# Post-norm and squares reworked onto PSUM scratch, with matmul and scratch banks kept apart from the GLA output projection onward

A Trainium2 kernel in Tile, reviewed for correctness before it was run.

## The reference

~~~python
import math
import jax, jax.numpy as jnp
from jax import lax
import numpy as np
D_MODEL = 1024
BATCH = 1
SEQ = 512
DEPTH = 2
DEC_BATCH = 8
DEC_SEQ = 4
PAST_LEN = 4096
PAGE_SIZE = 128
N_MIXERS = 2
N_GLA_LAYERS = (DEPTH + 1) // 2
N_S5_LAYERS = DEPTH // 2
GLA_HEADS = 4
GLA_DK = D_MODEL // 2 // GLA_HEADS
GLA_DV = D_MODEL // GLA_HEADS
GLA_QK = GLA_HEADS * GLA_DK
GLA_V = GLA_HEADS * GLA_DV
GLA_GATE_RANK = 16
GLA_GATE_TAU = 16.0
GLA_CHUNK = 64
GLA_IN = 2 * GLA_QK + 2 * GLA_V + GLA_GATE_RANK
S5_GROUP = 16
S5_GROUPS = D_MODEL // S5_GROUP
S5_STATE = 64
D_FF = 4 * D_MODEL
EPS = 1e-6
kernel_name = "gla_s5_interleaved_decoder_step"
def _rmsnorm(x, g):
    xf = x.astype(jnp.float32)
    y = xf * lax.rsqrt(jnp.mean(xf * xf, axis=-1, keepdims=True) + EPS)
    return (y * g.astype(jnp.float32)).astype(x.dtype)
def _gla_chunked(q, k, v, g, h0):
    b_, l_ = q.shape[0], q.shape[1]
    c = math.gcd(l_, GLA_CHUNK)
    n = l_ // c
    def chunks(t):
        return t.astype(jnp.float32).reshape(b_, n, c, GLA_HEADS, t.shape[-1]).transpose(1, 0, 3, 2, 4)
    q, k, v, g = chunks(q), chunks(k), chunks(v), chunks(g)
    bcum = jnp.cumsum(g, axis=3)
    b_last = bcum[..., -1:, :]
    b_ref = bcum[..., c // 2:c // 2 + 1, :]
    q_in = q * jnp.exp(bcum - b_ref)
    k_in = k * jnp.exp(b_ref - bcum)
    mask = jnp.tril(jnp.ones((c, c), dtype=bool))
    att = jnp.where(mask, jnp.einsum('nbhtk,nbhsk->nbhts', q_in, k_in), 0.0)
    o_intra = jnp.einsum('nbhts,nbhsv->nbhtv', att, v)
    u = jnp.einsum('nbhsk,nbhsv->nbhkv', k * jnp.exp(b_last - bcum), v)
    decay = jnp.exp(b_last[..., 0, :])
    def step(h, inp):
        d, uu = inp
        return d[..., None] * h + uu, h
    h_final, h_prev = lax.scan(step, h0.astype(jnp.float32), (decay, u))
    o_inter = jnp.einsum('nbhtk,nbhkv->nbhtv', q * jnp.exp(bcum), h_prev)
    o = (o_intra + o_inter).transpose(1, 0, 3, 2, 4).reshape(b_, l_, GLA_HEADS, GLA_DV)
    return o, h_final
def _gla_mixer(xn, h0, w_in, w_gate_up, b_gate, g_head, w_out):
    b_, l_, _ = xn.shape
    proj = xn @ w_in
    q, k, v, r, gl = jnp.split(proj, [GLA_QK, 2 * GLA_QK, 2 * GLA_QK + GLA_V, 2 * GLA_QK + 2 * GLA_V], axis=-1)
    gk = jax.nn.log_sigmoid((gl @ w_gate_up + b_gate).astype(jnp.float32)) / GLA_GATE_TAU
    q = q.reshape(b_, l_, GLA_HEADS, GLA_DK) * (GLA_DK ** -0.5)
    k = k.reshape(b_, l_, GLA_HEADS, GLA_DK)
    v = v.reshape(b_, l_, GLA_HEADS, GLA_DV)
    gk = gk.reshape(b_, l_, GLA_HEADS, GLA_DK)
    o, h = _gla_chunked(q, k, v, gk, h0)
    o = _rmsnorm(o, g_head.reshape(GLA_HEADS, GLA_DV)).reshape(b_, l_, GLA_V).astype(xn.dtype)
    o = o * jax.nn.silu(r)
    return o @ w_out, h.astype(h0.dtype)
def _s5_mixer(xn, h0_re, h0_im, w_in, a_re, a_im, log_step, b_re, b_im, c_re, c_im, d_skip, w_glu_a, w_glu_b):
    b_, l_, _ = xn.shape
    u = (xn @ w_in).astype(jnp.float32)
    ug = u.reshape(b_, l_, S5_GROUPS, S5_GROUP)
    ar, ai = a_re.astype(jnp.float32), a_im.astype(jnp.float32)
    dt = jnp.exp(log_step.astype(jnp.float32))[:, None]
    mag = jnp.exp(ar * dt)
    lam_re, lam_im = mag * jnp.cos(ai * dt), mag * jnp.sin(ai * dt)
    nr, ni = lam_re - 1.0, lam_im
    den = ar * ar + ai * ai
    z_re = (nr * ar + ni * ai) / den
    z_im = (ni * ar - nr * ai) / den
    br, bi = b_re.astype(jnp.float32), b_im.astype(jnp.float32)
    bb_re = z_re[..., None] * br - z_im[..., None] * bi
    bb_im = z_re[..., None] * bi + z_im[..., None] * br
    bu_re = jnp.einsum('blgc,gpc->lbgp', ug, bb_re)
    bu_im = jnp.einsum('blgc,gpc->lbgp', ug, bb_im)
    h0r, h0i = h0_re.astype(jnp.float32), h0_im.astype(jnp.float32)
    bu_re = bu_re.at[0].add(lam_re * h0r - lam_im * h0i)
    bu_im = bu_im.at[0].add(lam_re * h0i + lam_im * h0r)
    lam_re_t = jnp.broadcast_to(lam_re, (l_, 1, S5_GROUPS, S5_STATE))
    lam_im_t = jnp.broadcast_to(lam_im, (l_, 1, S5_GROUPS, S5_STATE))
    def combine(e1, e2):
        a1r, a1i, b1r, b1i = e1
        a2r, a2i, b2r, b2i = e2
        return (a1r * a2r - a1i * a2i,
                a1r * a2i + a1i * a2r,
                a2r * b1r - a2i * b1i + b2r,
                a2r * b1i + a2i * b1r + b2i)
    _, _, h_re, h_im = lax.associative_scan(combine, (lam_re_t, lam_im_t, bu_re, bu_im), axis=0)
    y = (jnp.einsum('lbgp,gcp->blgc', h_re, c_re.astype(jnp.float32))
         - jnp.einsum('lbgp,gcp->blgc', h_im, c_im.astype(jnp.float32))).reshape(b_, l_, D_MODEL)
    y = y + d_skip.astype(jnp.float32) * u
    z = jax.nn.gelu(y).astype(xn.dtype)
    out = (z @ w_glu_a) * jax.nn.sigmoid(z @ w_glu_b)
    return out, h_re[-1].astype(h0_re.dtype), h_im[-1].astype(h0_im.dtype)
def _trunk(x, gla_h0, s5_h0_re, s5_h0_im, prm):
    gla_states, s5_re, s5_im = [], [], []
    for i in range(DEPTH):
        j = i // N_MIXERS
        h = _rmsnorm(x, prm['g_pre_mix'][i])
        if i % N_MIXERS == 0:
            m, st = _gla_mixer(h, gla_h0[j], prm['gla_w_in'][j], prm['gla_w_gate_up'][j], prm['gla_b_gate'][j],
                               prm['gla_g_head'][j], prm['gla_w_out'][j])
            gla_states.append(st)
        else:
            m, sr, si = _s5_mixer(h, s5_h0_re[j], s5_h0_im[j], prm['s5_w_in'][j], prm['s5_a_re'][j], prm['s5_a_im'][j],
                                  prm['s5_log_step'][j], prm['s5_b_re'][j], prm['s5_b_im'][j], prm['s5_c_re'][j],
                                  prm['s5_c_im'][j], prm['s5_d'][j], prm['s5_w_glu_a'][j], prm['s5_w_glu_b'][j])
            s5_re.append(sr)
            s5_im.append(si)
        x = x + _rmsnorm(m, prm['g_post_mix'][i])
        h = _rmsnorm(x, prm['g_pre_mlp'][i])
        f = jnp.square(jax.nn.relu(h @ prm['w_up'][i])) @ prm['w_down'][i]
        x = x + _rmsnorm(f, prm['g_post_mlp'][i])
    return x, jnp.stack(gla_states), jnp.stack(s5_re), jnp.stack(s5_im)
def setup_inputs(seed: int = 0) -> dict:
    key = jax.random.key(seed)
    ks = jax.random.split(key, 32)
    nrm = lambda k, shape, s: jax.random.normal(k, shape, jnp.float32) * s
    n_idx = jnp.arange(S5_STATE, dtype=jnp.float32)
    return {
        'x_prompt': nrm(ks[0], (BATCH, SEQ, D_MODEL), 1.0),
        'x_sample': nrm(ks[1], (DEC_BATCH, DEC_SEQ, D_MODEL), 1.0),
        'state_gla': nrm(ks[2], (N_GLA_LAYERS, DEC_BATCH, GLA_HEADS, GLA_DK, GLA_DV), 0.5),
        'state_s5_re': nrm(ks[3], (N_S5_LAYERS, DEC_BATCH, S5_GROUPS, S5_STATE), 0.1),
        'state_s5_im': nrm(ks[4], (N_S5_LAYERS, DEC_BATCH, S5_GROUPS, S5_STATE), 0.1),
        'g_pre_mix': 1.0 + nrm(ks[5], (DEPTH, D_MODEL), 0.02),
        'g_post_mix': 1.0 + nrm(ks[6], (DEPTH, D_MODEL), 0.02),
        'g_pre_mlp': 1.0 + nrm(ks[7], (DEPTH, D_MODEL), 0.02),
        'g_post_mlp': 1.0 + nrm(ks[8], (DEPTH, D_MODEL), 0.02),
        'w_up': nrm(ks[9], (DEPTH, D_MODEL, D_FF), D_MODEL ** -0.5),
        'w_down': nrm(ks[10], (DEPTH, D_FF, D_MODEL), D_FF ** -0.5),
        'gla_w_in': nrm(ks[11], (N_GLA_LAYERS, D_MODEL, GLA_IN), D_MODEL ** -0.5),
        'gla_w_gate_up': nrm(ks[12], (N_GLA_LAYERS, GLA_GATE_RANK, GLA_QK), GLA_GATE_RANK ** -0.5),
        'gla_b_gate': nrm(ks[13], (N_GLA_LAYERS, GLA_QK), 0.1),
        'gla_g_head': 1.0 + nrm(ks[14], (N_GLA_LAYERS, GLA_V), 0.02),
        'gla_w_out': nrm(ks[15], (N_GLA_LAYERS, GLA_V, D_MODEL), GLA_V ** -0.5),
        's5_w_in': nrm(ks[16], (N_S5_LAYERS, D_MODEL, D_MODEL), D_MODEL ** -0.5),
        's5_a_re': -0.5 + nrm(ks[17], (N_S5_LAYERS, S5_GROUPS, S5_STATE), 0.01),
        's5_a_im': jnp.pi * n_idx + nrm(ks[18], (N_S5_LAYERS, S5_GROUPS, S5_STATE), 0.01),
        's5_log_step': jax.random.uniform(ks[19], (N_S5_LAYERS, S5_GROUPS), jnp.float32, math.log(1e-3), math.log(1e-1)),
        's5_b_re': nrm(ks[20], (N_S5_LAYERS, S5_GROUPS, S5_STATE, S5_GROUP), (2 * S5_GROUP) ** -0.5),
        's5_b_im': nrm(ks[21], (N_S5_LAYERS, S5_GROUPS, S5_STATE, S5_GROUP), (2 * S5_GROUP) ** -0.5),
        's5_c_re': nrm(ks[22], (N_S5_LAYERS, S5_GROUPS, S5_GROUP, S5_STATE), S5_STATE ** -0.5),
        's5_c_im': nrm(ks[23], (N_S5_LAYERS, S5_GROUPS, S5_GROUP, S5_STATE), S5_STATE ** -0.5),
        's5_d': nrm(ks[24], (N_S5_LAYERS, D_MODEL), 1.0),
        's5_w_glu_a': nrm(ks[25], (N_S5_LAYERS, D_MODEL, D_MODEL), D_MODEL ** -0.5),
        's5_w_glu_b': nrm(ks[26], (N_S5_LAYERS, D_MODEL, D_MODEL), D_MODEL ** -0.5),
    }
def reference(x_prompt, x_sample, state_gla, state_s5_re, state_s5_im, g_pre_mix, g_post_mix, g_pre_mlp, g_post_mlp,
              w_up, w_down, gla_w_in, gla_w_gate_up, gla_b_gate, gla_g_head, gla_w_out, s5_w_in, s5_a_re, s5_a_im,
              s5_log_step, s5_b_re, s5_b_im, s5_c_re, s5_c_im, s5_d, s5_w_glu_a, s5_w_glu_b):
    prm = {
        'g_pre_mix': g_pre_mix, 'g_post_mix': g_post_mix, 'g_pre_mlp': g_pre_mlp, 'g_post_mlp': g_post_mlp,
        'w_up': w_up, 'w_down': w_down,
        'gla_w_in': gla_w_in, 'gla_w_gate_up': gla_w_gate_up, 'gla_b_gate': gla_b_gate,
        'gla_g_head': gla_g_head, 'gla_w_out': gla_w_out,
        's5_w_in': s5_w_in, 's5_a_re': s5_a_re, 's5_a_im': s5_a_im, 's5_log_step': s5_log_step,
        's5_b_re': s5_b_re, 's5_b_im': s5_b_im, 's5_c_re': s5_c_re, 's5_c_im': s5_c_im, 's5_d': s5_d,
        's5_w_glu_a': s5_w_glu_a, 's5_w_glu_b': s5_w_glu_b,
    }
    b_p = x_prompt.shape[0]
    gla0 = jnp.zeros((N_GLA_LAYERS, b_p, GLA_HEADS, GLA_DK, GLA_DV), x_prompt.dtype)
    s50 = jnp.zeros((N_S5_LAYERS, b_p, S5_GROUPS, S5_STATE), x_prompt.dtype)
    y_prompt, gla_prompt, s5_re_prompt, s5_im_prompt = _trunk(x_prompt, gla0, s50, s50, prm)
    y_sample, gla_sample, s5_re_sample, s5_im_sample = _trunk(x_sample, state_gla, state_s5_re, state_s5_im, prm)
    return (y_prompt, y_sample, gla_prompt, gla_sample, s5_re_prompt, s5_im_prompt, s5_re_sample, s5_im_sample)
_drawn_inputs = setup_inputs
def setup_inputs(seed=0):
    import zlib
    import numpy as np
    out = dict(_drawn_inputs(seed))
    spreads = {}
    factors = {'g_post_mix': 2.937,
     'g_pre_mlp': 3.235,
     'g_post_mlp': 10.748,
     'gla_g_head': 3.673,
     's5_a_re': 66.626,
     's5_c_re': 2.795,
     's5_c_im': 2.749}
    for name, (base, spread) in spreads.items():
        noise = np.random.default_rng([zlib.crc32(name.encode()), seed]).standard_normal(out[name].shape)
        drawn = base * np.exp(spread * noise) if base else spread * noise
        out[name] = __import__('jax').numpy.asarray(drawn.astype(out[name].dtype))
    for name, factor in factors.items():
        out[name] = (out[name] * factor).astype(out[name].dtype)
    return out
~~~

## The kernel before

This version passed the check below.

Parts that the change does not touch are left out, as marked.

~~~python
from collections import defaultdict
from contextlib import ExitStack
import numpy as np
import concourse.bass as bass
import concourse.tile as tile
from concourse import mybir
F32 = mybir.dt.float32
F32R = mybir.dt.float32r
I32 = mybir.dt.int32
AF = mybir.ActivationFunctionType
OP = mybir.AluOpType
PSUM = bass.MemoryType.PSUM
DRAM = bass.MemoryType.DRAM
D = 1024
KD = D // 128
NS, NP = 32, 512
NT = NS + NP
HALF = [(0, 288), (288, 544)]
NH, DV = 4, 256
EPS = 1e-6
MAGIC = 12582912.0
C_ID, C_ONE, C_TRI, C_END = 0, 128, 256, 384
V_PRE, V_POST, V_MPRE, V_MPOST, V_HEAD, V_GATE, V_EPS, V_END = 0, 16, 32, 48, 64, 72, 76, 77
RING, RAW, LEAD = 5, 3, 9
QUAD = [(i, h) for h in (0, 1) for i in range(4)]
BIG = [(i, h) for h in (0, 1) for i in range(8)]
WID = 5
S5IN = [(i, h) for h in (0, 1) for i in range(WID)] + [(i, h) for i in range(WID, 8) for h in (0, 1)]
Q, B = (4, QUAD), (8, BIG)
MLP = [B, Q, Q] + [Q, Q, Q, Q] * 2 + [Q, Q, B]
PLAN = [Q] * 6 + [B] + MLP + [(8, S5IN)] + [Q, Q, B] + MLP
EXTRA_FROM = (6, 6 + len(MLP), 8 + len(MLP))
def f32(ap):
    return ap.bitcast(F32)
SL = (4,6)
POSTV = 1
BEATS = {5:(-2,),6:(-1,),7:(),8:(0,1),9:(2,),10:(3,),11:(4,),12:(5,),13:(6,),14:(7,),15:(8,)}
ZB = 7
MODE = 1
LAG = 3
FB = 20
OS = (1,2)
LT = 1
DD = (4,3)
DK = (0,0)
PK = (0,1)
PV = (2,3,4,5,6,7)
PO = ((2,3),(3,4),(4,5),(0,2),(5,7),(7,8))
HL = (0,0)
NW = 3
NQ = 2
LH = 5
PG = ("00","11","10")
GA = (2, (4, 11), 9, ((5, 8, 9, 10), (11, 12, 13, 14)), 6, 4)
HS = 1
XD = (1,5)
L9 = 0
NZ = 2
LW = {1:7,6:8,7:9,8:10,9:11,10:12,11:13,12:14,13:15}
PL = 0
class Builder:
    def __init__(self, tc, io):
        self.tc, self.nc, self.io = tc, tc.nc, io
        self.jobs = 0
        self.after = defaultdict(list)
        self.before_evac = defaultdict(list)
        self.hold, self.held = set(), []
        self.n_tiles = io["w"].shape[0]
        self.raw, self.wh, self.wl = {}, {}, {}
        self.is_cast, self.late = set(), []
        self.tile0 = 0
        self.plan()
        self.dve_ks = 1
        self.bg = []
        self.dve_win = None
        self.part = {}
    def load_raw(self, t):
        if t < self.n_tiles:
            r = self.p_raw.tile([128, KD, 128], F32, tag="raw", name="raw")
            self.nc.sync.dma_start(r, self.io["w"][t].rearrange("p (k m) -> p k m", k=KD))
            self.raw[t] = r
    def split_w(self, t, part=None, cast_only=False):
        if part is None:
            self.split_w(t, 0)
            self.split_w(t, 1)
            return
        nc = self.nc
        r = self.raw[t]
        if part == 0 and (t, 0) not in self.is_cast:
            pool = self.p_x if self.in_x[t] else self.p_w
            self.wh[t] = pool.tile([128, KD, 128], F32R, tag="wh", name="wh")
            self.wl[t] = pool.tile([128, KD, 128], F32R, tag="wl", name="wl")
        h, l = self.wh[t], self.wl[t]
        d = self.dve_ks if self.dve_win is None else self.dve_win
        a, b, c = part * 4, part * 4 + d, part * 4 + 4
        if (t, part) not in self.is_cast:
            nc.scalar.activation(h[:, a:c], r[:, a:c], AF.Copy)
        if cast_only:
            self.is_cast.add((t, part))
            return
        if b > a:
            nc.vector.tensor_sub(l[:, a:b], r[:, a:b], f32(h[:, a:b]))
        if c > b:
            nc.gpsimd.tensor_sub(l[:, b:c], r[:, b:c], f32(h[:, b:c]))
        if part:
            del self.raw[t]
            self.load_raw(t + RAW)
    def plan(self):
        first, last, self.in_x = {}, {}, {}
        j = t = 0
        opened = 0
        ready = {}
        for b, (n, order) in enumerate(PLAN):
            if b in EXTRA_FROM:
                opened = j
            for i, _ in order:
                first.setdefault(t + i, j)
                last[t + i] = j
                j += 1
            for i in range(n):
                self.in_x[t + i] = order is BIG and i >= 4
                ready[t + i] = opened if self.in_x[t + i] else 0
            t += n
        assert t == self.n_tiles
        slots = {False: [0] * RING, True: [0] * 4}
        self.split_at = defaultdict(list)
        at = 0
        for t in range(self.n_tiles):
            free = slots[self.in_x[t]]
            soon = free.pop(0) + 1
            if t > 3:
                soon = max(soon, ready[t], first[t] - LEAD)
                at = max(soon, min(at + 2, first[t] - 5))
                assert at < first[t], t
                self.split_at[at].append((t, 0))
                self.split_at[min(at + 1, first[t] - 1)].append((t, 1))
            free.append(last[t])
        self.wjob = 0
        self.block = 0
        self.flat = [(b, h) for b, (_, order) in enumerate(PLAN) for _, h in order]
    def bank(self, name):
        self.n_banks += 1
        if not self.apart and self.n_banks % 2:
            return self.held_bank()
        return self.p_ps.tile([128, 512], F32, tag="bank", name=name)
    def held_bank(self):
        return self.p_held.tile([128, 512], F32, tag="held", name="held")
    def job(self, t, hf, hi, lo, evac):
        c0, c1 = HALF[hf]
        n = c1 - c0
        for u in self.split_at.pop(self.wjob, []):
            self.split_w(*u)
        self.wjob += 1
        if (t, hf) not in self.part:
            self.part[t, hf] = [self.held_bank() if self.apart else self.bank("mm"), 0]
        self.advance(t, hf, hi, lo, KD)
        ps, _ = self.part.pop((t, hf))
        self.finish(ps[:, :n], evac)
    def advance(self, t, hf, hi, lo, k1, free=False):
        c0, c1 = HALF[hf]
        if (t, hf) not in self.part:
            self.part[t, hf] = [self.bank("mm") if free else self.held_bank(), 0]
        ps, k0 = self.part[t, hf]
        wh, wl = self.wh[t], self.wl[t]
        for k in range(k0, k1):
            for i, (a, b) in enumerate(((wh, hi), (wh, lo), (wl, hi))):
                self.nc.tensor.matmul(ps[:, :c1 - c0], a[:, k], b[:, k, c0:c1],
                                      start=(k == 0 and i == 0), stop=(k == KD - 1 and i == 2))
        self.part[t, hf][1] = max(k0, k1)
    def open_banks(self, ctx):
        self.p_ps, self.p_held = (ctx.enter_context(self.tc.tile_pool(name=n, bufs=4, space=PSUM)) for n in ("ps", "held"))
        self.apart, self.n_banks = False, 0
    def run_block(self, hi, lo, evac, between=None):
        n, order = PLAN[self.block]
        self.block += 1
        t = self.tile0
        self.tile0 += n
        for k, (i, hf) in enumerate(order):
            if between and k == len(order) // 2:
                between()
            self.job(t + i, hf, hi, lo, lambda ps, i=i, hf=hf: evac(i, hf, ps))
        for i in range(n):
            del self.wh[t + i], self.wl[t + i]
    def finish(self, ps, evac):
        j = self.jobs
        if self.bg:
            for u in self.split_at.get(self.wjob, []):
                self.split_w(*u, cast_only=True)
        if j in self.hold:
            self.held.append((ps, evac))
        else:
            for f in self.before_evac.pop(j, []):
                f()
            for p, e in self.held:
                e(p)
            self.held.clear()
            evac(ps)
        for f in self.after.pop(j, []):
            f()
        if self.bg:
            for f in self.bg.pop(0):
                f()
        for f in self.late:
            f()
        self.late.clear()
        self.jobs += 1
    def defer(self, n, f):
        self.after[self.jobs + n].append(f)
    def col_sums(self, s, n):
        ps = self.bank("sums")
        self.nc.tensor.matmul(ps[:, :n], self.cst[:, C_ONE:C_ONE + 128], s, start=True, stop=True)
        return ps[:, :n]
    def rsqrt(self, ps, n, scale, out):
        nc = self.nc
        y = self.p_t.tile([128, 288], F32, tag="ny", name="ny", bufs=1)
        a = self.p_t.tile([128, 288], F32, tag="na", name="na", bufs=1)
        v, y, a = out, y[:, :n], a[:, :n]
        nc.scalar.activation(y, ps, AF.Abs_reciprocal_sqrt, scale=scale, bias=self.vec[:, V_EPS:V_EPS + 1])
        nc.scalar.activation(v, ps, AF.Copy, scale=scale, bias=EPS)
        nc.vector.tensor_mul(a, y, y)
        nc.vector.scalar_tensor_tensor(a, a, -0.5, v, op0=OP.mult, op1=OP.mult)
        nc.vector.scalar_tensor_tensor(out, a, 1.5, y, op0=OP.add, op1=OP.mult)
    def square_into(self, s, src, n, first, eng=None, later=False):
        nc = self.nc
        if first:
            nc.scalar.activation(s, src, AF.Square)
            return
        q = self.p_t.tile([128, 288], F32, tag="sq", name="sq", bufs=5)
        nc.scalar.activation(q[:, :n], src, AF.Square)
        add = lambda: (eng or nc.gpsimd).tensor_tensor(s, s, q[:, :n], op=OP.add)
        if later:
            self.defer(1, add)
        else:
            add()
    def pre_hi(self, hf, k, g, on_dve=False, later=False, squares=None):
        nc = self.nc
        c0, c1 = HALF[hf]
        n = c1 - c0
        x = self.X[:, k, c0:c1]
        gk = self.vec[:, g + k:g + k + 1]
        if on_dve:
            nc.vector.tensor_scalar(self.xh[:, k, c0:c1], x, gk, None, op0=OP.mult)
        else:
            nc.scalar.activation(self.xh[:, k, c0:c1], x, AF.Copy, scale=gk)
        if squares is None:
            self.square_into(self.S2[hf][:, :n], x, n, k == 0, None, later)
        else:
            q = self.p_t.tile([128, 288], F32, tag="sq", name="sq", bufs=5)[:, :n]
            nc.scalar.activation(q, x, AF.Square)
            squares.append(q)
    def pre_lo(self, hf, k, g):
        c0, c1 = HALF[hf]
        self.nc.vector.scalar_tensor_tensor(self.xl[:, k, c0:c1], self.X[:, k, c0:c1], self.vec[:, g + k:g + k + 1],
                                            f32(self.xh[:, k, c0:c1]), op0=OP.mult, op1=OP.subtract)
    def pre_scale(self, hf, sums=None):
        c0, c1 = HALF[hf]
        n = c1 - c0
        if sums is None:
            sums = self.col_sums(self.S2[hf][:, :n], n)
        self.rsqrt(sums, n, 1.0 / D, self.rs[hf][:, :n])
    def post(self, hf, g_post, g_pre, sink=None):
        nc = self.nc
        c0, c1 = HALF[hf]
        n = c1 - c0
        R = {}
        def start():
            r = self.p_t.tile([128, 288], F32, tag="rp", name="rp", bufs=1)
            self.rsqrt(self.col_sums(self.S1[hf][:, :n], n), n, 1.0 / D, r[:, :n])
            R["r"] = r
        def step(ks):
            new = [k for k in ks if k < KD]
            xs, ms = ([t[:, k, c0:c1] for k in new] for t in (self.X, self.acc))
            for k, m in zip(new, ms):
                gk = self.vec[:, g_post + k:g_post + k + 1]
                nc.vector.scalar_tensor_tensor(m, m, gk, R["r"][:, :n], op0=OP.mult, op1=OP.mult)
            for x, m in zip(xs, ms):
                nc.vector.tensor_add(x, x, m)
            if g_pre is not None and ks[0]:
                self.pre_lo(hf, ks[0] - 1, g_pre)
            for k in new:
                if g_pre is not None:
                    self.pre_hi(hf, k, g_pre, hf == 0, True)
                if sink:
                    sink(hf, k)
            if g_pre is not None:
                for k in ks[1:]:
                    self.pre_lo(hf, k - 1, g_pre)
        at = self.wjob - 1
        blk = self.flat[at][0]
        nxt = [j for j in range(at, len(self.flat)) if self.flat[j][0] > blk and self.flat[j][1] == hf]
        gap = nxt[0] - at if nxt else 4
        lead = 1
        self.defer(lead, start)
        self.defer(0, lambda: setattr(self, "dve_win", DK[hf]))
        if hf:
            self.defer(8, lambda: setattr(self, "dve_win", None))
        slots = min(gap - 1 - lead, SL[hf])
        ks = list(range(KD + 1))
        for i in range(slots):
            part = ks[i * 9 // slots:(i + 1) * 9 // slots]
            self.defer(lead + i, lambda part=part: step(part))
        if g_pre is not None:
            late = HL[hf]
            self.hold.update(range(self.jobs + gap, self.jobs + gap + late))
            self.before_evac[self.jobs + gap + late].append(lambda: self.pre_scale(hf))
    def mlp(self, g_post, g_next, sink=None, after_first=None, before_last=None):
        nc = self.nc
        hh = self.p_p.tile([128, KD, NT], F32R, tag="Hh", name="hh")
        hl = self.p_p.tile([128, KD, NT], F32R, tag="Hl", name="hl")
        def up(m, hf, ps):
            c0, c1 = HALF[hf]
            n = c1 - c0
            r = self.p_t.tile([128, 288], F32, tag="r", name="r", bufs=3)
            nc.vector.scalar_tensor_tensor(r[:, :n], ps, 0.0, self.rs[hf][:, :n], op0=OP.max, op1=OP.mult)
            h = hh[:, m, c0:c1]
            nc.scalar.activation(r[:, :n], r[:, :n], AF.Square)
            nc.scalar.activation(h, r[:, :n], AF.Copy)
            self.late.append(lambda: nc.vector.tensor_sub(hl[:, m, c0:c1], r[:, :n], f32(h)))
        def down(b, m, hf, ps):
            c0, c1 = HALF[hf]
            a = self.acc[:, m, c0:c1]
            if b == 0:
                nc.scalar.activation(a, ps, AF.Copy)
            else:
                nc.vector.tensor_add(a, ps, a)
            if b == 3:
                self.m_done(m, hf, g_post, g_next, sink)
        for b in range(4):
            for part in ("up", "down"):
                if part == "down" and b == 3 and before_last:
                    before_last()
                sizes = (8,) if PLAN[self.block][0] == 8 else (4, 4)
                q = 0
                for n in sizes:
                    if part == "up":
                        self.run_block(self.xh, self.xl, lambda i, hf, ps: up(q + i, hf, ps))
                    else:
                        self.run_block(hh, hl, lambda i, hf, ps: down(b, q + i, hf, ps))
                    q += n
                if part == "up" and b == 0 and after_first:
                    after_first()
    def m_done(self, m, hf, g_post, g_next, sink=None):
        c0, c1 = HALF[hf]
        n = c1 - c0
        if sink and hf:
            self.last_done(m, g_post, sink)
            return
        self.square_into(self.S1[hf][:, :n], self.acc[:, m, c0:c1], n, m == 0,
                         self.nc.vector, hf and m < KD - LT)
        if m == KD - 1:
            self.post(hf, g_post, g_next, sink)
    def last_done(self, m, g, sink):
        nc = self.nc
        c0, c1 = HALF[1]
        n = c1 - c0
        a = self.acc[:, m, c0:c1]
        gk = self.vec[:, g + m:g + m + 1]
        S = self.S1[1][:, :n]
        if m < KD - 1:
            self.square_into(S, a, n, m == 0, nc.vector)
            nc.scalar.activation(a, a, AF.Copy, scale=gk)
            return
        ones = self.cst[:, C_ONE:C_ONE + 128]
        ps = self.bank("sums")[:, :n]
        nc.tensor.matmul(ps, ones, S, start=True, stop=False)
        q = self.p_t.tile([128, 288], F32, tag="sq", name="sq", bufs=5)[:, :n]
        nc.scalar.activation(q, a, AF.Square)
        nc.tensor.matmul(ps, ones, q, start=False, stop=True)
        nc.scalar.activation(a, a, AF.Copy, scale=gk)
        r = self.p_t.tile([128, 288], F32, tag="rp", name="rp", bufs=1)[:, :n]
        self.rsqrt(ps, n, 1.0 / D, r)
        for e, ks in ((nc.gpsimd, PK), (nc.vector, PV)):
            for i in range(len(ks) + 1):
                if i < len(ks):
                    a = self.acc[:, ks[i], c0:c1]
                    e.tensor_tensor(a, a, r, op=OP.mult)
                if i:
                    a, x = self.acc[:, ks[i - 1], c0:c1], self.X[:, ks[i - 1], c0:c1]
                    e.tensor_tensor(x, x, a, op=OP.add)
        for k, e in PO:
            sink(1, k, e)
    def gla(self, ctx):
        nc, io = self.nc, self.io
        g = ctx.enter_context(self.tc.tile_pool(name="gla", bufs=1))
        self.G = g
        self.att = [g.tile([128, 2, 128], F32, name=f"att{i}") for i in (0, 1)]
        self.att_s = g.tile([32, 32], F32, name="att_s")
# ... lines 388 to 390 left out
        ghi = self.p_p.tile([128, 8, NT], F32, tag="Hh", name="ghi")
        glo = self.p_p.tile([128, 8, NT], F32, tag="Hl", name="glo")
        self.bc, self.E, self.az = ghi[:, 0:4], glo[:, 0:4], glo[:, 4:8]
        self.par = [ghi[:, 4:8], self.az]
        self.glT = g.tile([96, NT], F32R, name="glT")
        self.reset = g.tile([128, NT], F32, name="reset")
        nc.gpsimd.memset(self.reset, 1.0)
        nc.gpsimd.memset(self.reset[:, 0:NS].rearrange("p (b t) -> p b t", t=4)[:, :, 0:1], 0.0)
        nc.gpsimd.memset(self.reset[:, NS:].rearrange("p (c t) -> p c t", t=64)[:, :, 0:1], 0.0)
        e = glo[:, 0:4].rearrange("p a b -> p (a b)")
        wgl = e[:, 0:128].rearrange("p (k m) -> p k m", k=KD)
        gu = e[:96, 128:640]
        msk = g.tile([128, 160], I32, name="msk")
        bmk = g.tile([96, 8], F32, name="bmk")
        self.msk, self.bmk = msk, bmk
        early = self.p_p.tile([128, KD * NT], F32R, tag="acc", name="early")
# ... lines 407 to 446 left out
        def gl_job(hf):
# ... lines 448 to 453 left out
            def evac(ps):
                r = self.p_t.tile([128, 288], F32, tag="sq", name="gr", bufs=5)[:96, :n]
# ... lines 456 to 467 left out
        for k in range(KD):
            self.after[1 + k // 4].append(lambda k=k: (self.pre_hi(1, k, V_PRE, k in XD), self.pre_lo(1, k, V_PRE)))
        self.after[GA[0]].append(lambda: self.gates_in(0))
        self.after[GA[2]].append(lambda: (self.gates_in(1), self.open_acc()))
        for hf in (0, 1):
            self.after[GA[1][hf]].append(lambda hf=hf: self.gates(hf))
            for h in range(NH):
                self.after[GA[3][hf][h]].append(lambda h=h, hf=hf: self.gates_sum(h, hf))
        self.after[7].append(lambda: self.load_state(0))
        for h in range(NH):
            par = self.par[h % 2]
            def evac(i, hf, ps):
# ... lines 480 to 483 left out
                else:
                    nc.vector.tensor_mul(par[:, i, c0:c1], ps, rs)
            self.after[self.jobs + (5 if h else GA[4])].append(lambda: self.head_gates(h, 0))
            self.run_block(self.xh, self.xl, evac, (lambda: gl_job(1)) if h == 0 else None)
            self.head(h)
        og = {}
        def r_evac(q, i, hf, ps):
# ... lines 491 to 493 left out
            r = self.p_t.tile([128, 288], F32, tag="r", name="r", bufs=3)
            nc.vector.tensor_mul(r[:, :n], ps, self.rs[hf][:, :n])
            nc.scalar.activation(r[:, :n], r[:, :n], AF.Silu)
            a = self.acc[:, m, c0:c1]
            nc.gpsimd.tensor_tensor(a, a, r[:, :n], op=OP.mult)
            if q:
                split_og(i, hf)
                split_og(m, hf)
        def split_og(m, hf):
            if not og:
                og["h"] = self.p_p.tile([128, KD, NT], F32R, tag="Hh", name="ogh")
                og["l"] = self.p_p.tile([128, KD, NT], F32R, tag="Hl", name="ogl")
            c0, c1 = HALF[hf]
            a = self.acc[:, m, c0:c1]
            nc.scalar.activation(og["h"][:, m, c0:c1], a, AF.Copy)
            nc.vector.tensor_sub(og["l"][:, m, c0:c1], a, f32(og["h"][:, m, c0:c1]))
        for q in (0, 4):
            self.run_block(self.xh, self.xl, lambda i, hf, ps: r_evac(q, i, hf, ps))
        return og
    def open_acc(self):
        self.acc = self.p_p.tile([128, KD, NT], F32, tag="acc", name="acc")
    def gla_out(self, og):
        nc = self.nc
        def out_evac(m, hf, ps):
            c0, c1 = HALF[hf]
            nc.scalar.activation(self.acc[:, m, c0:c1], ps, AF.Copy)
            self.m_done(m, hf, V_POST, V_MPRE)
        self.run_block(og["h"], og["l"], out_evac)
    def load_state(self, h):
        self.state = self.G.tile([128, 8, DV], F32, tag="S", name="S")
        self.nc.sync.dma_start(self.state, self.io["h0"][h])
    def gates_in(self, hf):
        nc = self.nc
        c0, c1 = HALF[hf]
        n = c1 - c0
        for h in range(NH):
            ps = self.bank("z")[:, :n]
            nc.tensor.matmul(ps, self.gu[:, h * 128:(h + 1) * 128], self.glT[:, c0:c1], start=True, stop=True)
            b = self.vec[:, V_GATE + h:V_GATE + h + 1]
            nc.scalar.activation(self.az[:, h, c0:c1], ps, AF.Abs, bias=b)
            nc.vector.tensor_scalar(self.bc[:, h, c0:c1], ps, b, 0.0, op0=OP.add, op1=OP.min)
    def gates(self, hf):
        nc = self.nc
# ... lines 537 to 540 left out
    def gates_sum(self, h, hf):
# ... lines 542 to 544 left out
        nc.vector.tensor_sub(b, b, self.az[:, h, c0:c1])
        nc.vector.tensor_tensor_scan(b, self.reset[:, c0:c1], b, 0.0, OP.mult, OP.add)
    def head_gates(self, h, hf):
        nc = self.nc
# ... lines 549 to 553 left out
        def parts(ap):
            r = [ap[:, nsh:].rearrange("p (c t) -> p c t", t=64)]
            if nsh:
                r.append(ap[:, :nsh].rearrange("p (c t) -> p c t", t=4))
            return r
        for bb, d, l in zip(parts(b), parts(e1), parts(e4)):
            c = bb.shape[2]
            mid = bb[:, :, c // 2:c // 2 + 1].to_broadcast(bb.shape)
            last = bb[:, :, c - 1:c].to_broadcast(bb.shape)
            nc.gpsimd.tensor_tensor(d, bb, mid, op=OP.subtract)
            nc.gpsimd.tensor_tensor(l, last, bb, op=OP.subtract)
        s = 1.0 / 16.0
        nc.scalar.activation(e3, b, AF.Exp, scale=s)
# ... lines 567 to 569 left out
        dec = self.G.tile([128, 4 + 8], F32, tag="dec", name="dec", bufs=2)
        d2 = self.G.tile([128, 2], F32, tag="d2", name="d2", bufs=2)
# ... lines 572 to 581 left out
        x = self.G.tile([128, 2, 2, 64], F32, tag="qkx", name="qkx")
# ... lines 583 to 595 left out
        if hf == 0:
            par = self.par[h % 2]
            self.v3 = self.G.tile([128, 3, 3, 32], F32, tag="v3", name="v3")
            nc.gpsimd.tensor_copy(self.v3[:, 0:2], par[:, 0:2, None, 0:NS].to_broadcast([128, 2, 3, 32]))
            nc.gpsimd.tensor_copy(self.v3[:, 2], e4[:, None, 0:NS].to_broadcast([128, 3, 32]))
    def head(self, h):
# ... lines 602 to 604 left out
        J = self.jobs
# ... lines 606 to 609 left out
        def turn(hf):
            vk = self.G.tile([128, 2, 384], F32, tag="vk", name="vk")
# ... lines 612 to 625 left out
        def turn_s():
# ... lines 627 to 631 left out
            vk3 = self.G.tile([96, 384], F32R, tag="vk3", name="vk3")
            vs = self.G.tile([32, DV], F32, tag="vs", name="vs")
            km = self.G.tile([96, 8, 128], F32R, tag="km", name="km")
# ... lines 635 to 642 left out
        def out(hf, s):
# ... lines 644 to 653 left out
            new = self.G.tile([128, DV], F32, tag="h", name="h", bufs=2)
# ... lines 655 to 672 left out
        def state_s(b0):
            vk3, _, km = st["s"]
            dec = self.hg[h, 0][0]
            for b in (b0, b0 + 2):
# ... lines 677 to 679 left out
                for i in (0, 1):
                    S = st["S"][:, b + i]
                    nc.vector.scalar_tensor_tensor(S, S, dec[:, 4 + b + i:5 + b + i], ps[:, i * DV:(i + 1) * DV],
                                                   op0=OP.mult, op1=OP.add)
            if b0:
                nc.sync.dma_start(io["gla_s"][h], st["S"])
                if h < NH - 1:
                    self.load_state(h + 1)
        def squares(hf):
            c0, c1 = HALF[hf]
            n = c1 - c0
# ... lines 691 to 693 left out
        def norm(hf):
# ... lines 695 to 697 left out
            r = self.p_t.tile([128, 288], F32, tag="rp", name="rp", bufs=1)
# ... lines 699 to 720 left out
    def s5_prepare(self, ctx):
        nc, io = self.nc, self.io
        p = ctx.enter_context(self.tc.tile_pool(name="s5p", bufs=1))
        V, G = nc.vector, nc.gpsimd
        sm = p.tile([128, 27, 32], F32, name="sm")
# ... lines 726 to 728 left out
        ldc = p.tile([128, 2, 32, 16], F32, name="ldc")
        tmp = p.tile([128, 320], F32, name="tmp")
        dsk = p.tile([32, 32], F32, name="dsk")
        iota = p.tile([128, 128], F32, name="iota")
        lp = p.tile([128, 2, 32, 5], F32, name="lp")
        eye = self.cst[0:32, C_ID:C_ID + 32]
        same = p.tile([32, 2, 16], F32, name="same")
        kk = p.tile([32, 2, 128], F32, name="kk")
        blk = p.tile([128, 1152], F32, name="blk")
# ... lines 738 to 771 left out
        PI = 3.1415925
        def reduce(x, hi, lo=None):
            n, s = t("rn"), t("rs")
            V.tensor_scalar(n, x, float(1 / (2 * np.pi)), None, op0=OP.mult)
# ... lines 776 to 780 left out
            if lo is not None:
                G.tensor_sub(lo, s, hi)
                G.tensor_sub(lo, lo, n)
        def sin_arg(eng, a):
            eng.tensor_scalar(a, a, PI, -PI, op0=OP.min, op1=OP.max)
        def cos_arg(eng, a, g):
            eng.tensor_scalar(g, a, 1.570796, -2 * np.pi, op0=OP.is_gt, op1=OP.mult)
            eng.tensor_add(a, a, g)
# ... lines 789 to 849 left out
        def z_rows():
            z4 = p.tile([128, 2, 32, 4], F32, tag="w", name="z4")
            zm = p.tile([128, 2, 16, 4, 2], F32, tag="q", name="zm")
# ... lines 853 to 859 left out
        def z_turn():
# ... lines 861 to 863 left out
            zt = p.tile([128, 2, 2, 64], F32, tag="zb", name="zt")
# ... lines 865 to 871 left out
        def bbar():
            self.bb = p.tile([128, 2, 32, 2, 16], F32, name="bb")
# ... lines 874 to 885 left out
        def unit_w(u):
            zb = p.tile([128, 2, 2, 64], F32, tag="zb", name="zb")
            bt = p.tile([128, 2, 2, 64], F32, tag="bt", name="bt")
# ... lines 889 to 893 left out
        def unit_w2(u):
            w = p.tile([128, 2, 2, 64], F32, tag="w", name="w")
# ... lines 896 to 905 left out
        def unit_q(u):
            q5 = p.tile([128, 2, 2, 5, 16], F32, tag="q", name="q5")
# ... lines 908 to 934 left out
        TURN = 6.283185
        def unit_t(u):
            a, m = (p.tile([128, 2, 128], F32, tag=n, name=n) for n in ("ta", "tm"))
# ... lines 938 to 948 left out
        def unit_s(u):
            cs = p.tile([128, 2, 2, 128], F32, tag="cs", name="cs")
# ... lines 951 to 964 left out
    def s5(self, ctx):
        nc, io = self.nc, self.io
        V, G = nc.vector, nc.gpsimd
        p = ctx.enter_context(self.tc.tile_pool(name="s5", bufs=1))
        h0 = p.tile([128, 2, 32, 8], F32, name="h0")
        fs = p.tile([128, 2, 32], F32, name="fs")
        ws = [s[:, :256].rearrange("p (q b) -> p q b", b=8) for s in self.S1]
        wt = [p.tile([128, 512], F32, name=f"wt{i}") for i in range(NW)]
        ct = [p.tile([128, 512], F32, name=f"ct{i}") for i in range(NW + 1)]
        qt = [p.tile([128, 512], F32, name=f"qt{i}") for i in range(NQ)]
        early = self.p_p.tile([128, 4, KD * NT // 4], F32, tag="Hh", name="early")
        us = self.p_p.tile([128, KD, NT], F32, tag="Hl", name="us")
        Z = {}
        st = defaultdict(dict)
        A = {}
        def open_area():
            area = self.p_p.tile([128, KD * NT], F32, tag="acc", name="area")
# ... lines 982 to 992 left out
            A["z"] = [cut(4, 136)] + [p.tile([128, 4, 136], F32, name=f"z{i}") for i in range(1, NZ)]
# ... lines 994 to 1004 left out
        def load_q(u):
            if u < 16:
                nc.sync.dma_start(qt[u % NQ], self.qd[u])
                m = p.tile([128, 2, 128], F32, tag="m", name="m", bufs=NQ)
# ... lines 1009 to 1020 left out
        def load_u(u):
            if u < 16:
                m, q = divmod(u, 2)
                U = p.tile([128, 2, 136], F32, tag="U", name="U", bufs=6)
# ... lines 1025 to 1040 left out
        def turn(u):
            ps, c = st[u].pop("ps"), cs(u)
            tp = [self.p_t.tile([128, 288], F32, tag="sq", name="rot", bufs=5)[:, :256].rearrange("p (q n) -> p q n", q=2)
# ... lines 1044 to 1088 left out
        def split_z(m, low):
            z = A["z"][m % NZ]
            if "h" not in Z:
                Z["h"] = self.p_p.tile([128, KD, NT], F32R, tag="Hh", name="zh")
# ... lines 1093 to 1097 left out
        def beat(i):
            live = lambda j: 0 <= j < 16
            if i >= 5 and i % 2 == 1 and (i - 5) // 2 < KD and i != 9:
                load_z((i - 5) // 2)
            if live(i - 3):
# ... lines 1103 to 1105 left out
            if live(i):
                states(i)
            lo = lambda: [split_z(m, True) for m in lows[i]]
            if live(i - 2):
                scan(i - 2, lo if i != 9 else lambda: None)
            else:
                lo()
            if live(i - 1):
                turned(i - 1)
# ... lines 1115 to 1120 left out
            if i == 9:
                lo()
                load_z(2)
            load_u(i + 2)
            if i + 1 >= ZB and (i + 1 - ZB) % 2 == 0 and (i + 1 - ZB) // 2 < KD:
                split_z((i + 1 - ZB) // 2, False)
        nc.sync.dma_start(h0, io["s5h0"])
        for u in (0, 5, 6):
# ... lines 1129 to 1131 left out
        for u in range(1, 5):
            load_w(u)
        lows = defaultdict(list)
        for m in range(KD):
            lows[9 + m if m < 2 else ZB + 2 * m].append(m)
        J = self.jobs
        self.after[J + 3].append(open_area)
        for s, beats in BEATS.items():
            for i in beats:
                self.after[J + s].append(lambda i=i: beat(i))
        done = max(i for b in BEATS.values() for i in b)
        OB = 6
        self.after[self.jobs + OB].append(lambda: setattr(self, 'apart', True))
        self.run_block(self.xh, self.xl, u_out)
        Z["l"] = zl = self.p_p.tile([128, KD, NT], F32R, tag="Hl", name="zl")
        zh = Z["h"]
        last = ZB + 2 * (KD - 1)
        for i in range(done + 1, last + 1):
            beat(i)
            if i >= ZB + LAG:
                k = min((i - ZB - LAG) // 2 + 1, KD - 1)
                more = [(2, 0), (3, 0), (2, 1), (3, 1)][:max(0, i - FB + 1)]
                for t, hf in [(0, 0), (1, 0), (0, 1), (1, 1)] + more:
                    self.advance(self.tile0 + t, hf, zh, zl, k, t > 1)
        f = [A["g"][i][:, 0].rearrange("p a b -> p (a b)").rearrange("p (q b) -> p q b", b=8) for i in (0, 1)]
        l4 = [self.l4[:, r, :, None].to_broadcast([128, 32, 8]) for r in (0, 1)]
        for r, op in ((0, OP.subtract), (1, OP.add)):
            G.tensor_tensor(f[0], l4[0], h0[:, r], op=OP.mult)
            G.tensor_tensor(f[1], l4[1], h0[:, 1 - r], op=OP.mult)
            G.tensor_tensor(f[0], f[0], f[1], op=op)
            G.tensor_tensor(ws[r], ws[r], f[0], op=OP.add)
            nc.sync.dma_start(io["s5_s"][:, r], ws[r])
        nc.sync.dma_start(io["s5_p"], fs)
        return zh, zl
    def glu(self, zh, zl):
        nc = self.nc
        V = nc.vector
        self.open_acc()
        def glu(i, q, hf, ps):
            c0, c1 = HALF[hf]
            m = q // 2 + i // 2
            a = self.acc[:, m, c0:c1]
            if i % 2 == 0:
                nc.scalar.activation(a, ps, AF.Copy)
                return
            s = self.p_t.tile([128, 288], F32, tag="r", name="s", bufs=3)
            nc.scalar.activation(s[:, :c1 - c0], ps, AF.Sigmoid)
            V.tensor_mul(a, a, s[:, :c1 - c0])
            self.m_done(m, hf, V_POST + 8, V_MPRE + 8)
        for q in (0, 4, 8):
            self.run_block(zh, zl, lambda i, hf, ps: glu(i, q, hf, ps))
            if q == 0:
                self.apart = False
    def run(self):
        nc, tc, io = self.nc, self.tc, self.io
        ctx = ExitStack()
        with ctx:
            ctx.enter_context(tc.manual_schedule())
            pool = lambda n, b=1, **k: ctx.enter_context(tc.tile_pool(name=n, bufs=b, **k))
            self.p_p = pool("keep")
            self.p_raw = pool("raw", RAW)
            self.p_w = pool("w", RING)
            self.p_t = pool("tmp")
            self.open_banks(ctx)
            p = self.p_p
            self.cst = p.tile([128, C_END], F32, name="cst")
            self.vec = p.tile([128, V_END], F32, name="vec")
            self.X = p.tile([128, KD, NT], F32, name="X")
            self.xh = p.tile([128, KD, NT], F32R, name="xh")
            self.xl = p.tile([128, KD, NT], F32R, name="xl")
            self.S1 = [p.tile([128, 288], F32, name=f"S1{h}") for h in (0, 1)]
            self.S2 = [p.tile([128, 288], F32, name=f"S2{h}") for h in (0, 1)]
            self.rs = [p.tile([128, 288], F32, name=f"rs{h}") for h in (0, 1)]
            with ExitStack() as g:
# ... lines 1206 to 1208 left out
            self.r4 = p.tile([128, 32], F32, name="r4")
            self.l4 = p.tile([128, 2, 32], F32, name="l4")
            dp = pool("scratch", space=DRAM)
            self.zd = dp.tile([2, 16, 4, 2, 2, 64], F32, name="zd")
            self.wd = dp.tile([16, 128, 1024], F32, name="wd")
            self.qd = dp.tile([16, 128, 512], F32, name="qd")
            self.md = dp.tile([32, 32, 256], F32, name="md")
            self.ud = dp.tile([8, 4, 128, 136], F32, name="ud")
            self.yd = dp.tile([8, 4, 128, 136], F32, name="yd")
# ... lines 1218 to 1222 left out
            def before_last():
                nonlocal extra
                assert not self.bg, len(self.bg)
                prep.close()
                self.dve_ks = 1
# ... lines 1228 to 1236 left out
    def open_extra(self):
        e = ExitStack()
        self.p_x = e.enter_context(self.tc.tile_pool(name="wx", bufs=4))
        return e
    def tail(self):
        nc, io = self.nc, self.io
        def sink(hf, k, end=None):
            c0, c1 = HALF[hf]
            ks = slice(k, end or k + 1)
            nc.sync.dma_start(io["y"][:, ks, c0:c1], self.X[:, ks, c0:c1])
        self.mlp(V_MPOST + 8, None, sink)
        while self.after:
            for f in self.after.pop(min(self.after)):
                f()
def tiles(w):
    k, m = w.shape[0] // 128, w.shape[1] // 128
    return w.reshape(k, 128, m, 128).transpose(2, 1, 0, 3).reshape(m, 128, k * 128)
def arrange(i):
# ... lines 1255 to 1298 left out
    a["gu"] = np.tile(i["gla_w_gate_up"][0], (6, 1))
# ... lines 1300 to 1315 left out
OUTS = {"y": (128, KD, NT), "gla_p": (NH, 128, DV), "gla_s": (NH, 128, 8, DV),
# ... lines 1317 to 1323 left out
def kernel(**inputs):
# ... lines 1325 to 1328 left out
    io = {n: nc.dram_tensor("in_" + n, v.shape, mybir.dt.from_np(v.dtype), kind="ExternalInput").ap()
          for n, v in arrays.items()}
    io.update({n: nc.dram_tensor("out_" + n, s, F32, kind="ExternalOutput").ap() for n, s in OUTS.items()})
# ... lines 1332 to 1336 left out
~~~

## The change

From `gla_out` to the end, the change keeps matmul accumulators in the four "held" banks and gives the four "ps" banks to scratch work. The post-norm product, the squares and the rsqrt seed move into those PSUM banks, and one bank serves first as the product and then as the square. The half-0 column sum is issued inside the next job, just before its last K slice. The reciprocal-sqrt table is touched early, so that the norm chain starts sooner.

~~~diff
--- before.py
+++ after.py
@@ -31,9 +31,9 @@
 PLAN = [Q] * 6 + [B] + MLP + [(8, S5IN)] + [Q, Q, B] + MLP
 EXTRA_FROM = (6, 6 + len(MLP), 8 + len(MLP))
 def f32(ap):
     return ap.bitcast(F32)
-SL = (4,6)
+SL = (5,6)
 POSTV = 1
 BEATS = {5:(-2,),6:(-1,),7:(),8:(0,1),9:(2,),10:(3,),11:(4,),12:(5,),13:(6,),14:(7,),15:(8,)}
 ZB = 7
 MODE = 1
@@ -63,8 +63,9 @@
         self.tc, self.nc, self.io = tc, tc.nc, io
         self.jobs = 0
         self.after = defaultdict(list)
         self.before_evac = defaultdict(list)
+        self.mid = defaultdict(list)
         self.hold, self.held = set(), []
         self.n_tiles = io["w"].shape[0]
         self.raw, self.wh, self.wl = {}, {}, {}
         self.is_cast, self.late = set(), []
@@ -152,8 +153,12 @@
             self.split_w(*u)
         self.wjob += 1
         if (t, hf) not in self.part:
             self.part[t, hf] = [self.held_bank() if self.apart else self.bank("mm"), 0]
+        if self.jobs in self.mid:
+            self.advance(t, hf, hi, lo, KD - 1)
+            for f in self.mid.pop(self.jobs):
+                f()
         self.advance(t, hf, hi, lo, KD)
         ps, _ = self.part.pop((t, hf))
         self.finish(ps[:, :n], evac)
     def advance(self, t, hf, hi, lo, k1, free=False):
@@ -211,29 +216,34 @@
         self.nc.tensor.matmul(ps[:, :n], self.cst[:, C_ONE:C_ONE + 128], s, start=True, stop=True)
         return ps[:, :n]
     def rsqrt(self, ps, n, scale, out):
         nc = self.nc
-        y = self.p_t.tile([128, 288], F32, tag="ny", name="ny", bufs=1)
+        y = self.bank("ny") if self.apart else self.p_t.tile([128, 288], F32, tag="ny", name="ny", bufs=1)
         a = self.p_t.tile([128, 288], F32, tag="na", name="na", bufs=1)
         v, y, a = out, y[:, :n], a[:, :n]
         nc.scalar.activation(y, ps, AF.Abs_reciprocal_sqrt, scale=scale, bias=self.vec[:, V_EPS:V_EPS + 1])
         nc.scalar.activation(v, ps, AF.Copy, scale=scale, bias=EPS)
-        nc.vector.tensor_mul(a, y, y)
-        nc.vector.scalar_tensor_tensor(a, a, -0.5, v, op0=OP.mult, op1=OP.mult)
+        nc.vector.tensor_mul(a, y, v)
+        nc.vector.scalar_tensor_tensor(a, a, -0.5, y, op0=OP.mult, op1=OP.mult)
         nc.vector.scalar_tensor_tensor(out, a, 1.5, y, op0=OP.add, op1=OP.mult)
-    def square_into(self, s, src, n, first, eng=None, later=False):
+    def square_into(self, s, src, n, first, eng=None, later=False, q=None):
         nc = self.nc
         if first:
             nc.scalar.activation(s, src, AF.Square)
             return
-        q = self.p_t.tile([128, 288], F32, tag="sq", name="sq", bufs=5)
-        nc.scalar.activation(q[:, :n], src, AF.Square)
-        add = lambda: (eng or nc.gpsimd).tensor_tensor(s, s, q[:, :n], op=OP.add)
+        if q is None:
+            q = self.squares(n)
+        nc.scalar.activation(q, src, AF.Square)
+        add = lambda: (nc.vector if self.apart else eng or nc.gpsimd).tensor_tensor(s, s, q, op=OP.add)
         if later:
             self.defer(1, add)
         else:
             add()
-    def pre_hi(self, hf, k, g, on_dve=False, later=False, squares=None):
+    def squares(self, n):
+        if self.apart:
+            return self.bank("sq")[:, :n]
+        return self.p_t.tile([128, 288], F32, tag="sq", name="sq", bufs=5)[:, :n]
+    def pre_hi(self, hf, k, g, on_dve=False, later=False, squares=None, q=None):
         nc = self.nc
         c0, c1 = HALF[hf]
         n = c1 - c0
         x = self.X[:, k, c0:c1]
@@ -242,11 +252,11 @@
             nc.vector.tensor_scalar(self.xh[:, k, c0:c1], x, gk, None, op0=OP.mult)
         else:
             nc.scalar.activation(self.xh[:, k, c0:c1], x, AF.Copy, scale=gk)
         if squares is None:
-            self.square_into(self.S2[hf][:, :n], x, n, k == 0, None, later)
+            self.square_into(self.S2[hf][:, :n], x, n, k == 0, None, later, q)
         else:
-            q = self.p_t.tile([128, 288], F32, tag="sq", name="sq", bufs=5)[:, :n]
+            q = self.squares(n)
             nc.scalar.activation(q, x, AF.Square)
             squares.append(q)
     def pre_lo(self, hf, k, g):
         c0, c1 = HALF[hf]
@@ -266,40 +276,43 @@
         def start():
             r = self.p_t.tile([128, 288], F32, tag="rp", name="rp", bufs=1)
             self.rsqrt(self.col_sums(self.S1[hf][:, :n], n), n, 1.0 / D, r[:, :n])
             R["r"] = r
+        fresh = []
         def step(ks):
-            new = [k for k in ks if k < KD]
-            xs, ms = ([t[:, k, c0:c1] for k in new] for t in (self.X, self.acc))
-            for k, m in zip(new, ms):
+            ms = [self.bank("xm")[:, :n] for k in ks]
+            for k, m in zip(ks, ms):
                 gk = self.vec[:, g_post + k:g_post + k + 1]
-                nc.vector.scalar_tensor_tensor(m, m, gk, R["r"][:, :n], op0=OP.mult, op1=OP.mult)
-            for x, m in zip(xs, ms):
+                nc.vector.scalar_tensor_tensor(m, self.acc[:, k, c0:c1], gk, R["r"][:, :n], op0=OP.mult, op1=OP.mult)
+            for k, m in zip(ks, ms):
+                x = self.X[:, k, c0:c1]
                 nc.vector.tensor_add(x, x, m)
-            if g_pre is not None and ks[0]:
-                self.pre_lo(hf, ks[0] - 1, g_pre)
-            for k in new:
-                if g_pre is not None:
-                    self.pre_hi(hf, k, g_pre, hf == 0, True)
-                if sink:
+            if g_pre is not None:
+                for k in fresh:
+                    self.pre_lo(hf, k, g_pre)
+                fresh[:] = ks
+                for k, m in zip(ks, ms):
+                    self.pre_hi(hf, k, g_pre, False, True, None, m)
+            if sink:
+                for k in ks:
                     sink(hf, k)
-            if g_pre is not None:
-                for k in ks[1:]:
-                    self.pre_lo(hf, k - 1, g_pre)
         at = self.wjob - 1
         blk = self.flat[at][0]
         nxt = [j for j in range(at, len(self.flat)) if self.flat[j][0] > blk and self.flat[j][1] == hf]
         gap = nxt[0] - at if nxt else 4
         lead = 1
-        self.defer(lead, start)
+        if hf:
+            self.defer(lead, start)
+        else:
+            self.mid[self.jobs + 1].append(start)
         self.defer(0, lambda: setattr(self, "dve_win", DK[hf]))
         if hf:
             self.defer(8, lambda: setattr(self, "dve_win", None))
         slots = min(gap - 1 - lead, SL[hf])
-        ks = list(range(KD + 1))
         for i in range(slots):
-            part = ks[i * 9 // slots:(i + 1) * 9 // slots]
+            part = list(range(KD))[i * KD // slots:(i + 1) * KD // slots]
             self.defer(lead + i, lambda part=part: step(part))
+        self.defer(lead + slots, lambda: step([]))
         if g_pre is not None:
             late = HL[hf]
             self.hold.update(range(self.jobs + gap, self.jobs + gap + late))
             self.before_evac[self.jobs + gap + late].append(lambda: self.pre_scale(hf))
@@ -347,8 +360,9 @@
             return
         self.square_into(self.S1[hf][:, :n], self.acc[:, m, c0:c1], n, m == 0,
                          self.nc.vector, hf and m < KD - LT)
         if m == KD - 1:
+            self.nc.scalar.activation(self.spare, self.vec[:, V_EPS:V_EPS + 1], AF.Abs_reciprocal_sqrt)
             self.post(hf, g_post, g_next, sink)
     def last_done(self, m, g, sink):
         nc = self.nc
         c0, c1 = HALF[1]
@@ -517,8 +531,9 @@
         def out_evac(m, hf, ps):
             c0, c1 = HALF[hf]
             nc.scalar.activation(self.acc[:, m, c0:c1], ps, AF.Copy)
             self.m_done(m, hf, V_POST, V_MPRE)
+        self.apart = True
         self.run_block(og["h"], og["l"], out_evac)
     def load_state(self, h):
         self.state = self.G.tile([128, 8, DV], F32, tag="S", name="S")
         self.nc.sync.dma_start(self.state, self.io["h0"][h])
@@ -1139,10 +1154,8 @@
         for s, beats in BEATS.items():
             for i in beats:
                 self.after[J + s].append(lambda i=i: beat(i))
         done = max(i for b in BEATS.values() for i in b)
-        OB = 6
-        self.after[self.jobs + OB].append(lambda: setattr(self, 'apart', True))
         self.run_block(self.xh, self.xl, u_out)
         Z["l"] = zl = self.p_p.tile([128, KD, NT], F32R, tag="Hl", name="zl")
         zh = Z["h"]
         last = ZB + 2 * (KD - 1)
@@ -1179,10 +1192,8 @@
             V.tensor_mul(a, a, s[:, :c1 - c0])
             self.m_done(m, hf, V_POST + 8, V_MPRE + 8)
         for q in (0, 4, 8):
             self.run_block(zh, zl, lambda i, hf, ps: glu(i, q, hf, ps))
-            if q == 0:
-                self.apart = False
     def run(self):
         nc, tc, io = self.nc, self.tc, self.io
         ctx = ExitStack()
         with ctx:
@@ -1195,8 +1206,9 @@
             self.open_banks(ctx)
             p = self.p_p
             self.cst = p.tile([128, C_END], F32, name="cst")
             self.vec = p.tile([128, V_END], F32, name="vec")
+            self.spare = p.tile([128, 1], F32, name="spare")
             self.X = p.tile([128, KD, NT], F32, name="X")
             self.xh = p.tile([128, KD, NT], F32R, name="xh")
             self.xl = p.tile([128, KD, NT], F32R, name="xl")
             self.S1 = [p.tile([128, 288], F32, name=f"S1{h}") for h in (0, 1)]
~~~

## The check

The check is the build for the chip, then a run in the instruction-level simulator with its race detector on. The run must end, and the outputs must be finite and agree with the reference within bounds. The ways it can end:

A. it passes
B. a data race: two accesses to the same memory (SBUF, PSUM or DRAM) that nothing orders, a PSUM bank conflict among them
C. a semaphore race: a wait that different increments can meet, or an increment or clear that is not ordered with a wait and can change what the wait sees
D. deadlock or hang: instructions wait on each other for ever, whether the build finds the cycle, the simulator stops, or the run times out
E. NaN or inf turns up in an output or on the way
F. wrong values: finite, but they differ from the reference by more than the check allows
G. a read of memory that was never written or still holds another tile's data, or an access out of bounds
H. the build refuses the kernel: no space, an operand or instruction that the hardware rules do not allow, or a check of the builder such as low-precision accumulation
I. the chip stops the program with an error

## The review, before the run

**Bank slots in `post`, half 0 (least trusted).** With `apart` true, `bank()` always returns the "bank" tag of `p_ps`, which has `bufs=4`. Four things draw on it here: `col_sums` ("sums"), `rsqrt` ("ny"), `squares()` ("sq"), and `step` through `ms = [self.bank("xm")[:, :n] for k in ks]`.

The trace below takes the `gla_out` block in BIG order. Half 0 ends at position 7, job J. Then gap = 9 and slots = min(7, 5) = 5, so the parts are [0], [1,2], [3], [4,5], [6,7] on `after[J+1]` to `after[J+5]`. All of them are registered at job J.

- J+1: the mid-job `start` uses sums and ny and frees both. `step([0])` uses xm0. Its square goes straight to `S2`, so xm0 is free after the add into X.
- J+2: the half-1 evacuation of m=1 calls `square_into(..., later=True)`. Bank A1 is written and its add is appended to `after[J+3]`. `step([1,2])` writes xm1 and xm2, squares into them, and appends both adds to `after[J+3]`. Live: A1, xm1, xm2.
- J+3: the evacuation of m=2 writes A2, so all four slots are live. `after[J+3]` then runs in list order: `step([3])`, registered at J, followed by the adds of A1, xm1 and xm2. `step([3])` needs a fifth slot for xm3.

The first write of xm3 is `nc.vector.scalar_tensor_tensor(m, ...)`. Every instruction that could free a slot is also on VectorE and later in its order, because `add` now chooses `nc.vector if self.apart`. A2's add is later still, on `after[J+4]`. Under `tc.manual_schedule()`, if each engine keeps the written order, VectorE waits on itself.

The shortage recurs: five live at J+4 (A2, xm3, A3, xm4, xm5) and six at J+5. The other half-0 posts that have a `g_pre` follow the same pattern.

The old code also overcommitted: six "sq" tiles against five buffers. There, however, ScalarE made the first write while VectorE and GpSimd did the releasing, so the blocked engine was never the one that freed the slot. That escape is gone. Only reordering within VectorE would save the new version.

**Half 1.** With six slots the parts are at most 2 and neighbours total at most 3. With S5IN, gap = 6 gives four parts of 2, so four live tiles, which just fits. No deferred S1 squares overlap them.

**Last MLP, half 0.** Gap = 4 gives two parts of 4. There is no `g_pre`, and the `last_done` adds are immediate, so exactly four are live. This fits.

**PSUM operand rules.** The Trainium skill's "PSUM — Partial Sum Buffer" page allows VectorE one PSUM tensor input and gives GpSimd none. `tensor_mul(a, y, v)`, both following `scalar_tensor_tensor` calls, `tensor_add(x, x, m)` and the square add each read one PSUM tensor. `add` avoids GpSimd, and `apart` never returns to False, so a PSUM q never reaches GpSimd. `last_done` keeps its matmul operand q in SBUF.

**Mid-job sum.** `col_sums` runs between `advance(..., KD - 1)` and `advance(..., KD)`. The job accumulator is in "held" and the sum is in "ps", so `start=True` clears another bank's bits. The half-0 adds into `S1[0]` are immediate, so the sum is complete.

**Order of results.** `fresh` delays `pre_lo` by one step and `step([])` flushes it. In S5IN the flush and last adds are on `after[J15+5]`, where J15 is the block's last job. `pre_scale(1)` is at J15+6, which is also the first half-1 job. Safe.

**Numerics.** `-0.5*(y*v)*y + 1.5` times y is the same Newton step. All PSUM scratch is fp32 and written before it is read.

**Space.** `spare` adds one float per partition, and "ny" keeps its SBUF slot. A small risk only.

**S5.** Beats that hold banks already ran with `apart` true. The early glu partials (2,0) and (3,0) take two "ps" banks and are evacuated before the first "sq" is needed.

Chances: A 0.19, B 0.02, C 0.01, D 0.68, E 0.01, F 0.03, G 0.02, H 0.03, I 0.01.

Forecast: D.

## The result

The version deadlocked.

~~~text
DeadlockException: Deadlock detected!
Tile xm_3138 (needed by I-3139, InstTensorScalarPtr from kernel.py::285) is waiting for a slot of tag 'bank' of pool 'ps' (bufs=4); all of that tag's slots are held by sq_3093, sq_3136, xm_3095, xm_3096.
Tile raw_3195 (needed by I-3196, InstDMACopy from kernel.py::81) is waiting for a slot of tag 'raw' (without tag= or offset=, a tile's tag is its name) of pool 'raw' (bufs=3); all of that tag's slots are held by raw_2864, raw_3019, raw_3108.
Tile held_3314 (needed by I-3315, InstMatmult from kernel.py::172) is waiting for a slot of tag 'held' (without tag= or offset=, a tile's tag is its name) of pool 'held' (bufs=4); all of that tag's slots are held by held_3152, held_3197, held_3244, held_3281.
If the tiles on a line above must be live at the same time, raise bufs= for their tag or give some of them another tag.
  line 1344, in kernel: with tile.TileContext(nc) as tc:
~~~

## The repair

A later version passed the same check. Against the failing version:

~~~diff
--- before.py
+++ after.py
@@ -229,19 +229,19 @@
         nc = self.nc
         if first:
             nc.scalar.activation(s, src, AF.Square)
             return
         if q is None:
             q = self.squares(n)
         nc.scalar.activation(q, src, AF.Square)
         add = lambda: (nc.vector if self.apart else eng or nc.gpsimd).tensor_tensor(s, s, q, op=OP.add)
         if later:
-            self.defer(1, add)
+            self.after[self.jobs + 1].insert(0, add)
         else:
             add()
     def squares(self, n):
         if self.apart:
             return self.bank("sq")[:, :n]
         return self.p_t.tile([128, 288], F32, tag="sq", name="sq", bufs=5)[:, :n]
     def pre_hi(self, hf, k, g, on_dve=False, later=False, squares=None, q=None):
         nc = self.nc
         c0, c1 = HALF[hf]
~~~

## Why

**The fault.** From `gla_out` on, `self.apart = True` sends "xm" and "sq" scratch to one tag of four slots, `self.p_ps.tile([128, 512], F32, tag="bank", name=name)`. `square_into` postpones the add that frees such a tile with `self.defer(1, add)`, which appends to `self.after[self.jobs + 1]`. `post` has already put `step` on those same lists. So each step that claims new slots stands before the adds that give slots back.

**Order of events.** Take the `gla_out` block, with J the job of its last half-0 tile. The gap is 9, so `slots` is min(7, 5) = 5 and the parts are [0], [1,2], [3], [4,5], [6,7] on J+1 to J+5.

1. J+2, evacuation of half 1, m=1: ScalarE squares into an "sq" bank, and its add is appended to J+3.
2. J+2, `step([1,2])`: two "xm" banks hold the products, then the squares of X. Their adds are appended to J+3.
3. J+3, evacuation of m=2: a second "sq" bank, with its add on J+4. Four slots are now taken.
4. J+3, deferred list: `step([3])`, registered at J, comes first, and its `scalar_tensor_tensor` needs a fifth slot. The three adds due on J+3 follow it.

The message shows this state. The holders, sorted by number, are sq_3093, xm_3095, xm_3096 and sq_3136, and the waiter is xm_3138: one square, a pair, one square, then the next step. In code order all four holders are claimed before the waiter, and all their releasing adds come after it.

With `nc.vector if self.apart`, those adds run on VectorE, as does the waiting instruction. VectorE therefore waits for adds queued behind its own stalled instruction.

The "raw" and "held" lines fit as consequences. `pre_hi` in that step now runs on ScalarE and reads the X that VectorE never updates. Behind it stand the accumulator evacuations, `nc.scalar.activation(self.acc[:, m, c0:c1], ps, AF.Copy)`, and later weight casts that read raw tiles.

**The repair.** Its one changed line is `self.after[self.jobs + 1].insert(0, add)`. At J+3 the adds of the "xm" pair and the first "sq" now precede `step([3])`. Three slots come free and only the second "sq" and the new "xm" remain.

Continuing the count, the peaks are 3 at J+4 and 4 at J+5 and J+6, each within `bufs=4`. This cures the cycle: no slot was added and no check was relaxed. The adds of a pair now run in reverse order, which can change only fp32 rounding, and the passing run accepted it. The repair contains no unrelated line.

It leaves `SL = (5,6)`, the PSUM scratch, the mid-job sum and the early table touch as they were, so none of these needed undoing. With the old value 4 and the adds still appended, the parts are pairs, and by the same count J+3 would need six slots (not run).

**What stays open.** The message names no block. `gla_out` is first in code order; the last block of the first MLP would give the same holders. The glu post would not, because its half-1 squares come only on every second job.

## On a chip

The builder refuses the program, so none reaches a chip. The same VectorE order with its slot waits should hang there too, since the Trainium skill's "PSUM — Partial Sum Buffer" page calls VectorE's queue strict FIFO; that is an inference and was not run.

## The review in hindsight

The forecast was right, and the count at J+3 decided it: A1, xm1, xm2 and A2 fill four slots, and `step([3])` stands before the adds in `after[J+3]`. The holders and the waiter that the tool named match these in kind and order. The second deciding step was noticing that all the releasing adds were now on VectorE, and that the earlier six-against-five overcommitment survived because ScalarE waited while VectorE and GpSimd released.

One sentence is too broad: "The other half-0 posts that have a `g_pre` follow the same pattern." In `glu`, `m_done` is called only for odd `i`. There J+3 and J+4 just fit, and the shortage first comes at J+5, where one "sq", xm4, xm5 and xm6 leave no slot for xm7. It still starves, but at another trip.

## What to carry to other kernels

When scratch moves to a pool with fewer slots, count the live tiles at each deferred callback in the order in which the list runs, including entries registered several jobs earlier. Then check which engine makes the blocked first write and which engine releases the slots. An overcommitted tag that passed while different engines waited and released can deadlock once both are the same in-order engine. Putting releases ahead of new claims can cure it without another slot.
